# Two-layer trunk of RMS-normed feed-forwards with recurrent and spatial token mixing

A Trainium2 kernel in raw Bass, and a series of changes to it. Each change is traced through the code, then its result is given.

The kernel keeps 520 tokens feature-major in `x` and streams 128-row weight units through four `raw` slots. The scalar queue cuts each unit and each activation tile into a high part and the vector queue into a low part, and `acc` on the tensor queue sums three products per k tile, mostly into one of two `main` PSUM pairs. The vector queue evacuates each group and raises `evac`, while `aux` takes the norm sums, the recurrent gates and the spatial products. The gpsimd queue adds the squares for the norms, computes the convolution of the eight sample columns and loads each layer's parameters. All order between queues comes from counted semaphores such as `unit`, `evac`, `ssum_s`, `st1`, `cs_s` and `hf_s`.

## The inputs

The reference program's inputs, by name, type and shape:

~~~text
x_prompt: float32 [1, 512, 1024]
x_sample: float32 [8, 1, 1024]
state_h: float32 [2, 8, 512]
state_conv: float32 [2, 8, 3, 512]
p_prompt: float32 [2, 1, 512, 256]
p_sample: float32 [2, 8, 1, 256]
n_ffn1: float32 [2, 1024]
w_ffn1_gate: float32 [2, 1024, 2816]
w_ffn1_up: float32 [2, 1024, 2816]
w_ffn1_down: float32 [2, 2816, 1024]
n_mix: float32 [2, 1024]
w_in: float32 [2, 1024, 2048]
ln_v_g: float32 [2, 512]
ln_v_b: float32 [2, 512]
w_s: float32 [2, 8, 128, 128]
b_s: float32 [2, 8, 128]
conv_w: float32 [2, 4, 512]
conv_b: float32 [2, 512]
w_r: float32 [2, 8, 64, 64]
b_r: float32 [2, 512]
w_i: float32 [2, 8, 64, 64]
b_i: float32 [2, 512]
lam: float32 [2, 512]
w_out: float32 [2, 1024, 1024]
n_ffn2: float32 [2, 1024]
w_ffn2_gate: float32 [2, 1024, 2816]
w_ffn2_up: float32 [2, 1024, 2816]
w_ffn2_down: float32 [2, 2816, 1024]
n_ple: float32 [2, 1024]
w_ple_gate: float32 [2, 1024, 1024]
w_ple_proj: float32 [2, 256, 1024]
n_final: float32 [1024]
~~~

## The kernel

This version passes the check below. Parts that the changes do not touch are left out, as marked.

~~~python
from contextlib import ExitStack
import concourse.bass as bass
from concourse import mybir
F32 = mybir.dt.float32
F32R = mybir.dt.float32r
ALU = mybir.AluOpType
ACT = mybir.ActivationFunctionType
P = 128
DEPTH, SEQ, NSAMP, DM, DFF, PLE = 2, 512, 8, 1024, 2816, 256
WA = WB = 512
CONV = 4
CHUNK = 128
HD = 64
TOK = SEQ + NSAMP
HALF = TOK // 2
XT = DM // P
MT = WA // P
NCH = SEQ // CHUNK
EPS = 1e-6
LRU_C = 8.0
FFN_CHUNKS = (8, 8, 6)
assert sum(FFN_CHUNKS) * P == DFF
SLOTS = 4
UNIT = 8 * P
AHEAD = 3
V_AFTER = 3
FFN_UNITS = sum(2 * t + XT for t in FFN_CHUNKS)
U_F1 = 0
U_XR = U_F1 + FFN_UNITS
U_GT = U_XR + MT
U_V = U_GT + V_AFTER
U_U = U_GT + 2 * MT
U_OUT = U_U + MT
U_F2 = U_OUT + XT
U_PP = U_F2 + FFN_UNITS
U_PG = U_PP + XT // 2
UNITS = U_PG + XT
TOTAL = DEPTH * UNITS
G_F1 = 0
G_XR = G_F1 + FFN_UNITS
G_GT = G_XR + MT
G_U = G_GT + MT
G_OUT = G_U + MT
G_F2 = G_OUT + XT
G_PP = G_F2 + FFN_UNITS
G_PG = G_PP + XT // 2
GROUPS = G_PG + XT
HT0 = sum(FFN_CHUNKS)
HT = 2 * HT0 + XT
FS_MIX = 2 * MT
FS = 2 * HT0 + FS_MIX + XT
def gate_unit(m):
    return U_GT + m if m < V_AFTER else U_V + MT + m - V_AFTER
V_G = 0
V_GF = V_G + DEPTH * 4 * XT
V_LAM = V_GF + XT
V_BR = V_LAM + DEPTH * MT
V_BI = V_BR + DEPTH * MT
V_CW = V_BI + DEPTH * MT
V_CB = V_CW + DEPTH * MT * CONV
V_W00 = V_CB + DEPTH * MT
V_B00 = V_W00 + DEPTH * MT
V_LG = V_B00 + DEPTH * MT
V_LB = V_LG + DEPTH * MT
NV = V_LB + DEPTH * MT
S_H, S_C, S_HS, S_CS = 0, 1, 4, 4 + NSAMP
NS = S_CS + 3 * NSAMP
def main_slot(g):
    layer, k = divmod(g, GROUPS)
    return (g + layer + (k >= G_GT + V_AFTER)) % 2
def trunk(nc, weights, x_in, p_in, vecs_in, ln_in, bs_in, ws_in, bd_in, sc_in, sh_in,
          y_out, st_out, v_out):
    ctx = ExitStack()
    with ctx:
        def sb(name, shape, dt=F32):
            return ctx.enter_context(nc.sbuf_tensor(name, shape, dt))
        def sem(name):
            return ctx.enter_context(nc.semaphore(name))
# ... lines 79 to 101 left out
        def region(at, *dims):
            n = 1
            for d in dims:
                n *= d
            v = mix[:, at:at + n]
            return (v if len(dims) == 1 else v.rearrange("p (a b) -> p a b", a=dims[0])), at + n
        XRW = TOK + CONV - 1
# ... lines 109 to 112 left out
        praw, _ = region(at, 2, TOK)
        vt, at = region(at, NCH + 1, WA)
        rs = sb("rs", [P, 3, TOK])
        rs_sum = rs[:, 2, :]
        def sq(n):
            return rs[:, n % 2, :]
        SUMS = XT - 2
        VN = 2 * (NCH + 1) + 1 + (NCH + 1)
        def vn_tile(t):
            return 2 * (NCH + 1) + 1 + t + 1
        Y_DVE = XT - 2
        CS_STEPS = 2 * CONV - 1
        LAM_STEPS = 25
# ... lines 126 to 133 left out
        main = [ctx.enter_context(nc.psum_tensor(f"main{i}", [P, 2, 512], F32)) for i in range(2)]
        aux = [ctx.enter_context(nc.psum_tensor(f"aux{i}", [P, 2, 512], F32)) for i in range(2)]
# ... lines 136 to 194 left out
        def pair(ps):
            return ps[:, :, 0:HALF]
        def halves(ap):
            return ap.rearrange("p (a b) -> p a b", a=2)
        def T(k):
            return tmp[:, k, :]
        def xparts(l):
            return parts[l % 2]
        def hparts(l):
            return parts[1 - l % 2]
        lru = [T(4), T(5), xr[:, 0, CONV - 1:XRW], xr[:, 1, CONV - 1:XRW]]
        def gain(stat, o):
            return vecs[:, V_G + stat * XT + o:V_G + stat * XT + o + 1]
        def vec(base, layer, m):
            c = base + layer * MT + m
            return vecs[:, c:c + 1]
        def used(n):
            if isinstance(n, int) and U_PP <= n % UNITS < U_PG:
                return 2 * PLE
            return UNIT
        block = ctx.enter_context(nc.Block())
        @block.sync
        def _(sp):
            sp.dma_start(vecs[:, :], vecs_in).then_inc(vec_s, 16)
            sp.dma_start(raw[:, 0, :], weights[0, :, :]).then_inc(raw_in[0], 16)
            for o in range(XT):
                sp.dma_start(x[:, o, :], x_in[:, o, :]).then_inc(x_in_s[o], 16)
            for n in range(1, SLOTS):
                sp.dma_start(raw[:, n, :], weights[n, :, :]).then_inc(raw_in[n], 16)
            with sp.Fori(1, TOTAL // SLOTS) as i:
                for s in range(SLOTS):
                    sp.wait_ge(wlo, i * SLOTS + (s - SLOTS + 1))
                    sp.dma_start(raw[:, s, :].rearrange("p (a n) -> p a n", a=1),
                                 weights[bass.ds(i * SLOTS + s, 1), :, :].rearrange("a p n -> p a n")
                                 ).then_inc(raw_in[s], 16)
            sp.wait_ge(stc, DEPTH * MT * 2)
            sp.wait_ge(pst, DEPTH * MT * 3)
            sp.dma_start(st_out, states[:, :, :, :].rearrange("p l m n -> p (l m n)")).then_inc(out_s, 16)
            for o in range(XT):
                if o < Y_DVE:
                    sp.wait_ge(y_s, o + 1)
                else:
                    sp.wait_ge(y_p, o - Y_DVE + 1)
                sp.dma_start(y_out[:, o, :], x[:, o, :]).then_inc(out_s, 16)
            sp.wait_ge(out_s, 16 * (1 + XT))
        @block.gpsimd
        def _(pool):
# ... lines 242 to 250 left out
            def load_layer(l):
                if l > 0:
                    pool.wait_ge(hlo, HT * l - HT + HT0 + XT)
                    pool.wait_ge(sg_ev, 2 * MT * l)
                    pool.wait_ge(stc, MT * 2 * l)
                    pool.wait_ge(pst, MT * 3 * l)
                pool.dma_start(ln[:, :, :], ln_in[l]).then_inc(par_s, 16)
                pool.dma_start(bs[:, :, :], bs_in[l]).then_inc(par_s, 16)
                pool.dma_start(ws[:, :, :], ws_in[l]).then_inc(par_s, 16)
                pool.dma_start(sconv[:, :, :, :].rearrange("p m k b -> p (m k b)"), sc_in[l]).then_inc(par_s, 16)
                pool.dma_start(sh0[:, :, :].rearrange("p m b -> p (m b)"), sh_in[l]).then_inc(par_s, 16)
                for q in range(2):
                    for j in range(2):
                        pool.dma_start(bd[HD * j:HD * j + HD, q, :, HD * j:HD * j + HD],
                                       bd_in[l, j, q]).then_inc(par_s, 16)
                pool.wait_ge(par_s, 9 * 16 * (l + 1))
                pool.affine_select(out=ws[:, :, :], in_=ws[:, :, :], compare_op=ALU.is_ge, fill=0.0,
                                   base=0, pattern=[[0, 2 * MT], [1, CHUNK]],
                                   channel_multiplier=-1).then_inc(mask_s, 1)
            def sums(stat):
                for o in range(1, XT - 1):
                    n = stat * XT + o
                    pool.wait_ge(sq_s, n + 1)
                    if o == 1:
                        if stat:
                            pool.wait_ge(st1, stat)
                        pool.tensor_tensor(rs_sum, sq(n - 1), sq(n), ALU.add).then_inc(ssum_s, 1)
                    else:
                        pool.wait_ge(ssum_s, stat * SUMS + o - 1)
                        pool.tensor_tensor(rs_sum, rs_sum, sq(n), ALU.add).then_inc(ssum_s, 1)
            def conv_states(l):
                for m in range(MT):
                    c = l * MT + m
                    pool.wait_ge(evac, l * GROUPS + G_XR + m + 1)
                    xs = xr[:, m % 2, SEQ + CONV - 1:XRW]
                    def cw(k):
                        return vecs[:, V_CW + c * CONV + k:V_CW + c * CONV + k + 1]
                    pool.tensor_scalar(xc[:, m, SEQ:TOK], sconv[:, m, 0, :], cw(0), vec(V_CB, l, m),
                                       ALU.mult, ALU.add).then_inc(cs_s, 1)
                    for k in range(1, CONV):
                        pool.wait_ge(cs_s, c * CS_STEPS + 2 * k - 1)
                        pool.tensor_scalar(tap, sconv[:, m, k, :] if k < CONV - 1 else xs, cw(k), None,
                                           ALU.mult).then_inc(cs_s, 1)
                        pool.wait_ge(cs_s, c * CS_STEPS + 2 * k)
                        pool.tensor_tensor(xc[:, m, SEQ:TOK], xc[:, m, SEQ:TOK], tap, ALU.add).then_inc(cs_s, 1)
                    pool.tensor_copy(states[:, l, m, S_C:S_C + 3], xr[:, m % 2, SEQ:SEQ + 3]).then_inc(pst, 1)
                    pool.tensor_copy(states[:, l, m, S_CS:S_CS + 2 * NSAMP],
                                     sconv[:, m, 1:3, :].rearrange("p k b -> p (k b)")).then_inc(pst, 1)
                    pool.tensor_copy(states[:, l, m, S_CS + 2 * NSAMP:NS],
                                     xr[:, m % 2, SEQ + 3:SEQ + 3 + NSAMP]).then_inc(pst, 1)
            sums(0)
            load_layer(0)
            for l in range(DEPTH):
                sums(4 * l + 1)
                conv_states(l)
                S = slice(P - 32, P)
                pool.wait_ge(vn, VN * l + vn_tile(NCH))
                pool.tensor_tensor(ln[S, 0, :], vt[S, NCH, :], ln[S, 0, :], ALU.mult).then_inc(vp, 1)
                pool.wait_ge(vp, 2 * l + 1)
                pool.tensor_tensor(ln[S, 0, :], ln[S, 0, :], ln[S, 1, :], ALU.add).then_inc(vp, 1)
                pool.wait_ge(vp, 2 * l + 2)
                pool.dma_start(v_out[l, :, :], ln[P - NSAMP:P, 0, :]).then_inc(v_st, 16)
                pool.wait_ge(v_st, 16 * (l + 1))
                pool.wait_ge(sg, MT * (l + 1))
                pool.dma_start(praw, p_in[l]).then_inc(p_s, 16)
                sums(4 * l + 2)
                if l + 1 < DEPTH:
                    load_layer(l + 1)
                sums(4 * l + 3)
                sums(4 * l + 4)
            pool.wait_ge(rb_s, 4 * DEPTH + 1)
            for o in range(Y_DVE, XT):
                pool.wait_ge(yg, o + 1)
                pool.tensor_tensor(x[:, o, :], proj[:, o, :], rstd_b[:, :], ALU.mult).then_inc(y_p, 1)
        @block.tensor
        def _(pe):
            def acc(ps, s, kts, hi, lo, order=None, k_wait=None, stop=None, mids=None, col0=0):
                order = order or range(kts)
                order = list(order)
                for a, k in enumerate(order):
                    if k_wait is not None:
                        k_wait(a)
                    w = slice(col0 + k * P, col0 + (k + 1) * P)
                    for b, (ww, xx) in enumerate(((w_hi, hi), (w_hi, lo), (w_lo, hi))):
                        for q in range(2):
                            last = pe.matmul(ps[:, q, 0:HALF], ww[:, s, w], xx[:, k, q * HALF:(q + 1) * HALF],
                                             start=(a == 0 and b == 0), stop=(a == kts - 1 and b == 2))
                    if mids and a in mids:
                        mids[a]()
                return last
            def weights_in(n):
                pe.wait_ge(wlo, n + 1)
            def free_main(G, first_after_v=0, layer=0):
                if first_after_v == 1:
                    pe.wait_ge(evac, G)
                elif first_after_v == 2:
                    pe.wait_ge(v_ev, (NCH + 1) * (layer + 1))
                else:
                    if not (isinstance(G, int) and G < 2):
                        pe.wait_ge(evac, G - 1)
            def stat1(stat):
                if stat == 0:
                    pe.wait_ge(const_s, 7)
                pe.wait_ge(ssum_s, SUMS * (stat + 1))
                for q in range(2):
                    pe.matmul(aux[1][:, q, 0:HALF], ones[:, :], rs_sum[:, q * HALF:(q + 1) * HALF],
                              start=True, stop=False)
                pe.wait_ge(sq_s, XT * (stat + 1))
                for q in range(2):
                    last = pe.matmul(aux[1][:, q, 0:HALF], ones[:, :], sq(XT - 1)[:, q * HALF:(q + 1) * HALF],
                                     start=False, stop=True)
                last.then_inc(st1, 1)
            def ffn(l, which, u0, g0):
                stat = 4 * l + 2 * which
                n, G, h = l * UNITS + u0, l * GROUPS + g0, l * HT + which * (HT0 + XT)
                for c, tiles in enumerate(FFN_CHUNKS):
                    def up(n, G, par, first=False):
                        for j in range(2 * 2):
                            weights_in(n + j)
                            free_main(G + j)
                            kw, mids = None, None
                            if first and j == 0:
                                kw = lambda a: pe.wait_ge(xlo, XT * stat + a + 1)
                                mids = {6: lambda: stat1(stat)}
                            acc(main[(par + j) % 2], j, XT, *xparts(l), k_wait=kw,
                                mids=mids).then_inc(unit, 1)
                    par = main_slot(G)
                    start = 0
                    if c == 0:
                        up(n, G, par, True)
                        start = 1
                    with pe.Fori(start, tiles // 2) as i:
                        up(i * 4 + n, i * 4 + G, par)
                    n, G, h = n + 2 * tiles, G + 2 * tiles, h + tiles
                    with pe.Fori(0, 2) as i:
                        for j in range(4):
                            weights_in(i * 4 + (n + j))
                            free_main(i * 4 + (G + j))
                            kw = None
                            if j == 0:
                                kw = lambda a: pe.wait_ge(hlo, h - tiles + a + 1)
                            acc(main[(par + j) % 2], j, tiles, *hparts(l), k_wait=kw).then_inc(unit, 1)
                    n, G = n + XT, G + XT
            def lru_gates(l, m):
                pe.wait_ge(conv_s, (CONV - 1) * (l * MT + m + 1))
                pe.wait_ge(cs_s, CS_STEPS * (l * MT + m + 1))
                if m == 0:
                    pe.wait_ge(par_s, 9 * 16 * (l + 1))
                    pe.wait_ge(rt_s, l + 1)
                    pe.wait_ge(bs_s, MT * (l + 1))
                else:
                    pe.wait_ge(ri_ev, 2 * (l * MT + m))
                for g in range(2):
                    for q in range(2):
                        last = pe.matmul(aux[g][:, q, 0:HALF], bd[:, g, m, :],
                                         xc[:, m, q * HALF:(q + 1) * HALF], start=True, stop=True)
                last.then_inc(ri, 1)
            for l in range(DEPTH):
                N, G0 = l * UNITS, l * GROUPS
# ... lines 410 to 412 left out
                for m in range(MT):
                    n, G = N + U_XR + m, G0 + G_XR + m
                    weights_in(n)
                    free_main(G)
                    kw, mids = None, None
                    if m == 0:
                        kw = lambda a: pe.wait_ge(xlo, XT * stat + a + 1)
                        mids = {6: lambda: stat1(stat)}
                    if m == 3:
                        mids = {6: lambda: lru_gates(l, 0)}
                    acc(main[main_slot(G)], m, XT, x_hi, x_lo, k_wait=kw, mids=mids).then_inc(unit, 1)
                    if m == 2:
                        pe.wait_ge(rb_s, stat + 1)
                        for t in range(NCH + 1):
                            c = t * P if t < NCH else TOK - P
                            last = pe.matmul(aux[0][:, 0, t:t + 1], rstd_b[:, c:c + P], ident[:, 0:1],
                                             start=True, stop=True)
                        last.then_inc(tm, 1)
                        pe.wait_ge(mask_s, l + 1)
                        for t in range(MT):
                            for j in range(2):
                                last = pe.matmul(aux[0][HD * j:HD * (j + 1), 1, t * CHUNK:(t + 1) * CHUNK],
                                                 ones[:, 0:HD], ws[:, 2 * t + j, :], start=True, stop=True)
                        last.then_inc(rsum, 1)
                def output_gate(m):
                    n, G = N + gate_unit(m), G0 + G_GT + m
                    weights_in(n)
                    free_main(G, first_after_v=m - V_AFTER + 1 if m >= V_AFTER else 0, layer=l)
                    acc(main[main_slot(G)], n % SLOTS, XT, x_hi, x_lo,
                        mids={4: lambda: lru_gates(l, m + 1)} if m < V_AFTER else None).then_inc(unit, 1)
                for m in range(V_AFTER):
                    output_gate(m)
                pe.wait_ge(ri_ev, 2 * MT * (l + 1))
                pe.wait_ge(evac, G0 + G_GT + V_AFTER - 1)
                vs = main[main_slot(G0 + G_GT + V_AFTER) ^ 1][:, 0, :]
                for u in range(MT):
                    weights_in(N + U_V + u)
                    for kk in range(2):
                        k = 2 * u + kk
                        for b, (ww, xx) in enumerate(((w_hi, x_hi), (w_hi, x_lo), (w_lo, x_hi))):
                            for t in range(NCH + 1):
                                c = t * P if t < NCH else TOK - P
                                last = pe.matmul(vbank[t] if t < NCH else vs, xx[:, k, c:c + P],
                                                 ww[:, (U_V + u) % SLOTS, kk * WA:(kk + 1) * WA],
                                                 start=(k == 0 and b == 0), stop=(k == XT - 1 and b == 2))
                    last.then_inc(unit, 1)
                for m in range(V_AFTER, MT):
                    output_gate(m)
                for m in range(MT):
                    n, G = N + U_U + m, G0 + G_U + m
                    weights_in(n)
                    free_main(G, first_after_v=MT - V_AFTER + m + 1, layer=l)
                    acc(main[main_slot(G)], m, XT, x_hi, x_lo).then_inc(unit, 1)
                    if m == 0:
                        pe.wait_ge(vn, VN * l + vn_tile(NCH))
                    if m >= 2:
                        pe.wait_ge(sg_ev, 2 * (l * MT + m - 1))
                    for c in range(NCH):
# ... lines 471 to 474 left out
                    pe.matmul(aux[m % 2][:, 1, 0:NSAMP], vt[:, NCH, m * P:(m + 1) * P],
                              ident[:, P - NSAMP:P], start=True, stop=True).then_inc(sg, 1)
                n, G, par = N + U_OUT, G0 + G_OUT, main_slot(G0 + G_OUT)
                with pe.Fori(0, 2) as i:
# ... lines 479 to 504 left out
                for j in range(XT):
                    weights_in(n + j)
                    free_main(G + j)
                    acc(main[main_slot(G + j)], j % SLOTS, XT, x_hi, x_lo,
                        k_wait=(lambda a: pe.wait_ge(xlo, XT * stat + a + 1)) if j == 0 else None).then_inc(unit, 1)
            stat1(4 * DEPTH)
        @block.scalar
        def _(act):
            def hi(n, s, wait_used=True):
                if isinstance(n, int) and n >= TOTAL:
                    return
                act.wait_ge(raw_in[s], (n + (SLOTS - s)) * (16 // SLOTS))
                if wait_used and n >= SLOTS:
                    act.wait_ge(unit, n - (SLOTS - 1))
                c = used(n)
                act.activation(w_hi[:, s, 0:c], raw[:, s, 0:c], ACT.Copy).then_inc(whi, 1)
            def prep(stat, o, wait, ready=None):
                n = stat * XT + o
                wait()
                if stat < 4 * DEPTH:
                    act.activation(xparts(stat // 4)[0][:, o, :], x[:, o, :], ACT.Copy,
                                   scale=gain(stat, o)).then_inc(xhi, 1)
                if o >= 2:
                    act.wait_ge(ssum_s, stat * SUMS + max(1, o - 2))
                act.activation(sq(n), x[:, o, :], ACT.Square).then_inc(sq_s, 1)
                if stat == 4 * DEPTH:
                    act.activation(proj[:, o, :], x[:, o, :], ACT.Copy,
                                   scale=vecs[:, V_GF + o:V_GF + o + 1]).then_inc(yg, 1)
            tables = [0]
            def table(func):
                if tables[0]:
                    act.wait_ge(table_s, tables[0])
                act.activation(scratch, eps, func).then_inc(table_s, 1)
                tables[0] += 1
            def root(stat):
                act.wait_ge(st1, stat + 1)
                act.activation(halves(rstd_b[:, :]), pair(aux[1]), ACT.Sqrt, scale=1.0 / DM, bias=eps).then_inc(std_s, 1)
            def function(G, func, src, dst):
                act.wait_ge(evac, G + 1)
                act.activation(dst, src, func).then_inc(f_s, 1)
            def split_hi(l, count, k):
                act.wait_ge(hf_s, count)
                act.activation(hparts(l)[0][:, bass.ds(k, 1), :], tmp[:, 3:4, :], ACT.Copy).then_inc(hhi, 1)
            def ffn(l, which, u0, g0):
                stat = 4 * l + 2 * which
                n, G, h = l * UNITS + u0, l * GROUPS + g0, l * HT + which * (HT0 + XT)
                root(stat)
                for c, tiles in enumerate(FFN_CHUNKS):
                    with act.Fori(0, tiles // 2) as i:
                        for j in range(2):
                            function(i * 4 + (G + 2 * j), ACT.Silu, T(0), T(1))
                            hi(i * 4 + (n + 2 * j + AHEAD), (2 * j + AHEAD) % 4, False)
                            split_hi(l, i * 2 + (h + j + 1), i * 2 + j)
                            hi(i * 4 + (n + 2 * j + 1 + AHEAD), (2 * j + 1 + AHEAD) % 4, False)
                    n, G, h = n + 2 * tiles, G + 2 * tiles + XT, h + tiles
                    if l == 0 and which == 0 and c == 0:
                        act.wait_ge(lamv, 1)
                        act.activation(lt[:, 1, :], lt[:, 0, :], ACT.Exp).then_inc(lama, 1)
                    for o in range(XT):
                        if c == 2:
                            prep(stat + 1, o, lambda: act.wait_ge(evac, l * GROUPS + g0 + FFN_UNITS - XT + o + 1))
                        hi(n + o + AHEAD, (o + AHEAD) % 4)
                    n += XT
            act.wait_ge(vec_s, 16)
            hi(0, 0)
            for o in range(XT):
                prep(0, o, lambda: act.wait_ge(x_in_s[o], 16))
            for n in range(1, AHEAD):
                hi(n, n)
            act.wait_ge(const_s, 7)
            for l in range(DEPTH):
                N, G0 = l * UNITS, l * GROUPS
                ffn(l, 0, U_F1, G_F1)
                root(4 * l + 1)
                def lru_sigmoids(m):
                    c = l * MT + m
                    act.wait_ge(ri, c + 1)
                    act.activation(halves(T(m)), pair(aux[0]), ACT.Sigmoid, bias=vec(V_BR, l, m)).then_inc(ri_ev, 1)
                    if m >= 2:
                        act.wait_ge(ix_s, c - 1)
                    act.activation(halves(sq(m)), pair(aux[1]), ACT.Sigmoid, bias=vec(V_BI, l, m)).then_inc(ri_ev, 1)
                def cut_y(count, src, k):
                    act.wait_ge(hf_s, count)
                    act.activation(hparts(l)[0][:, k, :], src, ACT.Copy).then_inc(hhi, 1)
                for m in range(MT):
                    act.wait_ge(evac, G0 + G_XR + m + 1)
                    c = l * MT + m
                    act.activation(xc[:, m, 0:SEQ], xr[:, m % 2, 0:SEQ], ACT.Identity, bias=vec(V_CB, l, m),
                                   scale=vecs[:, V_CW + c * CONV:V_CW + c * CONV + 1]).then_inc(ca_s, 1)
                    hi(N + U_XR + m + AHEAD, (U_XR + m + AHEAD) % SLOTS, False)
                for m in range(V_AFTER):
# ... lines 596 to 608 left out
                for m in range(MT):
                    act.wait_ge(lw, 3 * (l * MT + m + 1))
                    act.activation(lru[m], lru[m], ACT.Sqrt).then_inc(lr, 1)
                hi(N + U_V + AHEAD + 1, (U_V + AHEAD + 1) % SLOTS)
                hi(N + U_V + AHEAD + 2, (U_V + AHEAD + 2) % SLOTS)
                table(ACT.Gelu_apprx_tanh)
                act.wait_ge(rt_s, l + 1)
                act.wait_ge(unit, N + U_V + MT)
                vs = main[main_slot(G0 + G_GT + V_AFTER) ^ 1][:, 0, :]
                for t in range(NCH + 1):
                    act.activation(vt[:, t, :], vbank[t] if t < NCH else vs, ACT.Gelu_apprx_tanh,
                                   scale=rstd_t[:, t:t + 1]).then_inc(v_ev, 1)
                table(ACT.Sqrt)
                hi(N + U_U + 1, (U_U + 1) % SLOTS)
                act.wait_ge(vn, VN * l + 2 * (NCH + 1))
                act.activation(vstd, mv[:, :, 1], ACT.Sqrt, bias=eps).then_inc(va, 1)
                for m in range(V_AFTER):
                    function(G0 + G_GT + m, ACT.Gelu_apprx_tanh, gt[:, m, :], gt[:, m, :])
                for m in range(V_AFTER):
                    cut_y(l * HT + HT0 + m + 1, lru[m], MT + m)
                for m in range(V_AFTER, MT):
                    function(G0 + G_GT + m, ACT.Gelu_apprx_tanh, gt[:, m, :], gt[:, m, :])
                    hi(N + U_U + 2, (U_U + 2) % SLOTS)
                    cut_y(l * HT + HT0 + m + 1, lru[m], MT + m)
                for m in range(MT):
                    function(G0 + G_U + m, ACT.Gelu_apprx_tanh, T(0), T(1))
                    cut_y(l * HT + HT0 + MT + m + 1, T(3), m)
                    hi(N + U_U + m + AHEAD, (m + AHEAD) % 4)
                table(ACT.Sqrt)
                for o in range(XT):
                    prep(4 * l + 2, o, lambda: act.wait_ge(evac, G0 + G_OUT + o + 1))
                    hi(N + U_OUT + o + AHEAD, (o + AHEAD) % 4)
                act.wait_ge(p_s, 16 * (l + 1))
                act.activation(pe_hi[:, :, :].rearrange("p a b -> p (a b)"),
                               praw.rearrange("p a b -> p (a b)"), ACT.Copy).then_inc(p_a, 1)
                ffn(l, 1, U_F2, G_F2)
                for u in range(4):
                    hi(N + U_PP + u + AHEAD, (u + AHEAD) % 4)
                    if u % 2 == 0:
                        act.wait_ge(unit, N + U_PP + u + 1)
                        for o in range(2):
                            act.activation(halves(proj[:, 2 * u + o, :]), pair(aux[o]), ACT.Copy).then_inc(pp_ev, 1)
                root(4 * l + 3)
                for o in range(XT):
# ... lines 653 to 661 left out
        def _(dve):
            def lo(n, s):
                if isinstance(n, int) and n >= TOTAL:
                    return
                dve.wait_ge(whi, n + 1)
                c = used(n)
                dve.tensor_tensor(w_lo[:, s, 0:c], raw[:, s, 0:c], w_hi[:, s, 0:c], ALU.subtract).then_inc(wlo, 1)
            def x_lo(stat, o):
                dve.wait_ge(xhi, stat * XT + o + 1)
                hi_, lo_ = xparts(stat // 4)
                dve.scalar_tensor_tensor(lo_[:, o, :], x[:, o, :], gain(stat, o), hi_[:, o, :],
                                         ALU.mult, ALU.subtract).then_inc(xlo, 1)
            def rstd(stat):
                dve.wait_ge(std_s, stat + 1)
                dve.reciprocal(rstd_b[:, :], rstd_b[:, :]).then_inc(rb_s, 1)
                dve.wait_ge(rb_s, stat + 1)
            def scaled(dst, g, sem_, u=None):
                dve.tensor_tensor(halves(dst), pair(main[g]), halves(rstd_b[:, :]), ALU.mult).then_inc(sem_, 1)
            def split_lo(l, count, k):
                dve.wait_ge(hhi, count)
                hi_, lo_ = hparts(l)
                dve.tensor_tensor(lo_[:, bass.ds(k, 1), :], tmp[:, 3:4, :], hi_[:, bass.ds(k, 1), :],
                                  ALU.subtract).then_inc(hlo, 1)
            def softplus():
                step = [0]
                def lam(ins):
                    step[0] += 1
                    ins.then_inc(lamv, 1)
                    dve.wait_ge(lamv, step[0])
                L = vecs[:, V_LAM:V_LAM + DEPTH * MT]
# ... lines 692 to 707 left out
            def ffn(l, which, u0, g0):
                stat = 4 * l + 2 * which
                n, G, h, g = l * UNITS + u0, l * GROUPS + g0, l * HT + which * (HT0 + XT), l * FS + which * (HT0 + FS_MIX)
                par = main_slot(G)
                rstd(stat)
                for c, tiles in enumerate(FFN_CHUNKS):
                    with dve.Fori(0, tiles // 2) as i:
                        for j in range(2):
                            dve.wait_ge(unit, i * 4 + (n + 2 * j + 1))
                            dve.tensor_tensor(halves(T(0)), pair(main[par]), halves(rstd_b[:, :]), ALU.mult).then_inc(evac, 1)
                            dve.wait_ge(evac, i * 4 + (G + 2 * j + 1))
                            lo(i * 4 + (n + 2 * j + AHEAD), (2 * j + AHEAD) % 4)
                            dve.wait_ge(unit, i * 4 + (n + 2 * j + 2))
                            dve.tensor_tensor(halves(T(2)), pair(main[1 - par]), halves(rstd_b[:, :]), ALU.mult).then_inc(evac, 1)
                            dve.wait_ge(evac, i * 4 + (G + 2 * j + 2))
                            dve.wait_ge(f_s, i * 2 + (g + j + 1))
                            dve.tensor_tensor(T(3), T(1), T(2), ALU.mult).then_inc(hf_s, 1)
                            split_lo(l, i * 2 + (h + j + 1), i * 2 + j)
                            lo(i * 4 + (n + 2 * j + 1 + AHEAD), (2 * j + 1 + AHEAD) % 4)
                    n, G, h, g = n + 2 * tiles, G + 2 * tiles, h + tiles, g + tiles
                    if l == 0 and which == 0 and c == 0:
                        softplus()
                    for o in range(XT):
                        dve.wait_ge(unit, n + o + 1)
                        dve.scalar_tensor_tensor(halves(x[:, o, :]), pair(main[(par + o) % 2]), 0.5,
                                                 halves(x[:, o, :]), ALU.mult, ALU.add).then_inc(evac, 1)
                        if c == 2:
                            x_lo(stat + 1, o)
                        lo(n + o + AHEAD, (o + AHEAD) % 4)
                    n, G = n + XT, G + XT
            dve.wait_ge(vec_s, 16)
            lo(0, 0)
            for o in range(XT):
                dve.wait_ge(x_in_s[o], 16)
                x_lo(0, o)
            for n in range(1, AHEAD):
                lo(n, n)
            dve.wait_ge(const_s, 7)
            for l in range(DEPTH):
                N, G0 = l * UNITS, l * GROUPS
                ffn(l, 0, U_F1, G_F1)
                rstd(4 * l + 1)
                def step(ins, sem_, count):
                    ins.then_inc(sem_, 1)
                    dve.wait_ge(sem_, count)
                def conv(m):
                    c, b = l * MT + m, m % 2
                    dve.wait_ge(ca_s, c + 1)
                    for k in range(1, CONV):
                        q = V_CW + c * CONV + k
                        step(dve.scalar_tensor_tensor(xc[:, m, 0:SEQ], xr[:, b, k:k + SEQ], vecs[:, q:q + 1],
                                                      xc[:, m, 0:SEQ], ALU.mult, ALU.add),
                             conv_s, c * (CONV - 1) + k)
                def i_x(m):
                    c = l * MT + m
                    dve.wait_ge(ri_ev, 2 * c + 2)
                    dve.tensor_tensor(xc[:, m, :], sq(m), xc[:, m, :], ALU.mult).then_inc(ix_s, 1)
                dve.wait_ge(par_s, 9 * 16 * (l + 1))
                for m in range(MT):
                    c = l * MT + m
                    b = m % 2
                    dve.wait_ge(unit, N + U_XR + m + 1)
                    if c >= 2:
                        dve.wait_ge(pst, 3 * (c - 1))
                    scaled(xr[:, b, CONV - 1:XRW], main_slot(G0 + G_XR + m), evac)
                    dve.wait_ge(evac, G0 + G_XR + m + 1)
                    lo(N + U_XR + m + AHEAD, (m + AHEAD) % SLOTS)
                    conv(m)
                    if m == 2:
                        dve.wait_ge(tm, l + 1)
                        dve.tensor_copy(rstd_t, aux[0][:, 0, 0:NCH + 1]).then_inc(rt_s, 1)
                        dve.wait_ge(rsum, l + 1)
                        for t in range(MT):
                            dve.scalar_tensor_tensor(bs[:, t, :], aux[0][:, 1, t * CHUNK:(t + 1) * CHUNK],
                                                     vec(V_LB, l, t), bs[:, t, :], ALU.mult, ALU.add).then_inc(bs_s, 1)
                for m in range(V_AFTER):
                    dve.wait_ge(unit, N + gate_unit(m) + 1)
                    scaled(gt[:, m, :], main_slot(G0 + G_GT + m), evac)
                    lo(N + gate_unit(m) + AHEAD, (gate_unit(m) + AHEAD) % SLOTS)
# ... lines 787 to 812 left out
                vdone = [VN * l]
                def vstep(ins, wait=True):
                    vdone[0] += 1
                    ins.then_inc(vn, 1)
                    if wait:
                        dve.wait_ge(vn, vdone[0])
# ... lines 819 to 822 left out
                lo(N + U_U + 1, (U_U + 1) % SLOTS)
                dve.wait_ge(va, l + 1)
                vstep(dve.reciprocal(vrstd, vstd))
                for t in range(NCH + 1):
                    vstep(dve.tensor_scalar(vt[:, t, :], vt[:, t, :], mv[:, t, 0:1], vrstd[:, t:t + 1],
                                            ALU.subtract, ALU.mult), wait=False)
                def y_b(m):
                    count = l * HT + HT0 + m + 1
                    dve.wait_ge(f_s, l * FS + HT0 + m + 1)
                    dve.tensor_tensor(lru[m], lru[m], gt[:, m, :], ALU.mult).then_inc(hf_s, 1)
                    dve.wait_ge(hhi, count)
                    hi_, lo_ = hparts(l)
                    dve.tensor_tensor(lo_[:, MT + m, :], lru[m], hi_[:, MT + m, :], ALU.subtract).then_inc(hlo, 1)
                for m in range(V_AFTER):
                    y_b(m)
                for m in range(V_AFTER, MT):
                    dve.wait_ge(unit, N + gate_unit(m) + 1)
                    scaled(gt[:, m, :], main_slot(G0 + G_GT + m), evac)
                    lo(N + U_U + 2, (U_U + 2) % SLOTS)
                    y_b(m)
                for m in range(MT):
                    c = l * MT + m
                    dve.wait_ge(unit, N + U_U + m + 1)
                    scaled(T(0), main_slot(G0 + G_U + m), evac)
                    dve.wait_ge(sg, c + 1)
                    dve.scalar_tensor_tensor(T(2)[:, 0:SEQ].rearrange("p (n i) -> p n i", n=NCH),
                                             aux[m % 2][:, 0, :].rearrange("p (n i) -> p n i", n=NCH), vec(V_LG, l, m),
                                             bs[:, m:m + 1, :].broadcast_to([P, NCH, CHUNK]),
                                             ALU.mult, ALU.add).then_inc(sg_ev, 1)
                    step(dve.tensor_scalar(T(2)[:, SEQ:TOK], aux[m % 2][:, 1, 0:NSAMP], vec(V_LG, l, m),
                                           vec(V_LB, l, m), ALU.mult, ALU.add), vfm, c + 1)
                    step(dve.tensor_scalar(T(2)[:, SEQ:TOK], T(2)[:, SEQ:TOK], vec(V_W00, l, m), vec(V_B00, l, m),
                                           ALU.mult, ALU.add), sg_ev, 2 * c + 2)
                    dve.wait_ge(f_s, l * FS + HT0 + MT + m + 1)
                    dve.tensor_tensor(T(3), T(1), T(2), ALU.mult).then_inc(hf_s, 1)
                    split_lo(l, l * HT + HT0 + MT + m + 1, m)
                    lo(N + U_U + m + AHEAD, (m + AHEAD) % SLOTS)
                for o in range(XT):
                    dve.wait_ge(unit, N + U_OUT + o + 1)
                    dve.tensor_tensor(halves(x[:, o, :]), pair(main[main_slot(G0 + G_OUT + o)]),
                                      halves(x[:, o, :]), ALU.add).then_inc(evac, 1)
                    x_lo(4 * l + 2, o)
                    lo(N + U_OUT + o + AHEAD, (o + AHEAD) % 4)
                dve.wait_ge(p_a, l + 1)
# ... lines 867 to 869 left out
                for u in range(4):
                    dve.wait_ge(unit, N + U_PP + u + 1)
                    for o in range(2 if u % 2 else 0):
                        dve.tensor_copy(halves(proj[:, 2 * u + o, :]),
                                        pair(main[(main_slot(G0 + G_PP) + o) % 2])).then_inc(evac, 1)
                    lo(N + U_PP + u + AHEAD, (u + AHEAD) % SLOTS)
                rstd(4 * l + 3)
# ... lines 877 to 899 left out
    def put(block):
        nonlocal at
        out[at, :, :block.shape[1]] = block
        at += 1
    def columns(a, o, k0, kn):
        return a[k0 * P:(k0 + kn) * P, o * P:(o + 1) * P].reshape(kn, P, P).transpose(1, 0, 2).reshape(P, kn * P)
    def ffn(gate, up, down):
        f = 0
        for tiles in FFN_CHUNKS:
            for k in range(f, f + tiles):
                put(columns(gate, k, 0, XT))
                put(columns(up, k, 0, XT))
            for o in range(XT):
                put(columns(down, o, f, tiles))
            f += tiles
# ... lines 915 to 937 left out
def kernel(**inputs):
# ... lines 939 to 942 left out
    def feature_tiles(v):
        return np.moveaxis(v.reshape(*v.shape[:-1], v.shape[-1] // P, P), -1, 0)
    def tokens(prompt, sample, tiles):
        rows = np.concatenate([prompt, sample], 0)
        return np.ascontiguousarray(rows.T.reshape(tiles, P, TOK).transpose(1, 0, 2))
    def per_head(v):
        return feature_tiles(np.repeat(v, HD, axis=1))
# ... lines 950 to 973 left out
    for name in arrays:
        args.append(nc.dram_tensor(name + "_dram", arrays[name].shape, F32, kind="ExternalInput").ap())
    for name, shape in outs.items():
        args.append(nc.dram_tensor(name + "_out", shape, F32, kind="ExternalOutput").ap())
# ... lines 978 to 988 left out
~~~

## The check

Each version is built for the chip and then run in the instruction-level simulator with its race detector on. The run must end, and the outputs must be finite and agree with the reference within bounds. A version can fail by a data race (a PSUM bank conflict among them), a semaphore race, a deadlock, NaN or inf, wrong values, a read of memory that it has not written, or a refusal by the build. The simulator fills memory that was never written with NaN and refuses most reads of bytes that still belong to an earlier tile.

## Change 1, to the kernel above

~~~diff
--- before.py
+++ after.py
@@ -461,7 +461,7 @@
                 for m in range(MT):
                     n, G = N + U_U + m, G0 + G_U + m
                     weights_in(n)
-                    free_main(G, first_after_v=MT - V_AFTER + m + 1, layer=l)
+                    free_main(G)
                     acc(main[main_slot(G)], m, XT, x_hi, x_lo).then_inc(unit, 1)
                     if m == 0:
                         pe.wait_ge(vn, VN * l + vn_tile(NCH))
~~~

The tensor queue's loop over the U groups now calls `free_main(G)` with its default arguments, so the wait for `m == 0` becomes `evac` at `G - 1` in place of `v_ev`. Two things are to be checked: whether every Gelu read of `vs` ends before group `m == 0` writes `main[main_slot(G)]`, and whether the groups with `m >= 1` start only once their `main` slot is evacuated.

In layer 0 `main_slot(75)` is 0, so `vs`, taken with `^ 1`, is the first bank of `main[1]`. U group `m == 0` is G = 76 and `main_slot(76)` is 1, so its `start=True` matmuls write that bank. The fifth Gelu on the scalar queue reads `vs` and raises `v_ev`. The group now waits for `evac` at 75, the evacuation of gate 2, which `output_gate(3)` has already awaited. `weights_in(n)` counts a subtraction for unit 80, whose high part, `hi(N + U_V + AHEAD + 2, (U_V + AHEAD + 2) % SLOTS)`, is issued ahead of the Gelu loop. The wait on `vn` stands behind this `acc`.

Groups 1 to 3 passed 3, 4 and 5, which already took the last branch of `free_main`. G = 77 waits for `evac` at 76, gate 3, the last user of `main[0]`; these groups hold.

Nothing orders group 0 after the Gelu of `vs`. The Trainium skill's page "PSUM — Partial Sum Buffer" states that two engines on one bank and quadrant collide, reads included.

Verdict: it fails with a data race.

Result: the version failed with a data race.

~~~text
PsumBankConflict: PSUM bank conflict (core 0): PE WRITE(main1) and the earlier Activation READ(main1) both use PSUM bank 2, partitions 0-31, and nothing orders them: the earlier instruction is Activation instruction #190 and engine PE is only synchronized with Activation instructions through #184. Two engines may not access one 2048-byte PSUM bank within the same 32-partition quadrant at the same time, reads included and whether or not their bytes overlap (here partitions 0-127 on Activation and 0-127 on PE): the bank is one single-ported RAM per partition and the hardware does not arbitrate. On trn2 the NEFF runs to completion and NRT reports TRAINIUM_NC_ERROR_TYPE_PSUM_COLLISION (NRT_EXEC_COMPLETED_WITH_ERR, code 1004), a colliding read can return corrupted data and a colliding Activation or DVE write is mostly dropped; measured for every pairing of a PE write, an Activation read or write and a DVE read or write in one block, clean across quadrants and across banks. Order the two with a semaphore wait, or put them on different banks. (neuron-cc's scheduler fences such pairs, in a pass concourse does not run; Tile serializes the accesses to each PSUM bank.)
[cut]
~~~

## Change 2, to the kernel above

~~~diff
--- before.py
+++ after.py
@@ -417,11 +417,11 @@
                     kw, mids = None, None
                     if m == 0:
                         kw = lambda a: pe.wait_ge(xlo, XT * stat + a + 1)
-                        mids = {6: lambda: stat1(stat)}
+                        mids = {7: lambda: stat1(stat)}
                     if m == 3:
                         mids = {6: lambda: lru_gates(l, 0)}
                     acc(main[main_slot(G)], m, XT, x_hi, x_lo, k_wait=kw, mids=mids).then_inc(unit, 1)
-                    if m == 2:
+                    if m == 1:
                         pe.wait_ge(rb_s, stat + 1)
                         for t in range(NCH + 1):
                             c = t * P if t < NCH else TOK - P
@@ -439,7 +439,7 @@
                     weights_in(n)
                     free_main(G, first_after_v=m - V_AFTER + 1 if m >= V_AFTER else 0, layer=l)
                     acc(main[main_slot(G)], n % SLOTS, XT, x_hi, x_lo,
-                        mids={4: lambda: lru_gates(l, m + 1)} if m < V_AFTER else None).then_inc(unit, 1)
+                        mids={6: lambda: lru_gates(l, m + 1)} if m < V_AFTER else None).then_inc(unit, 1)
                 for m in range(V_AFTER):
                     output_gate(m)
                 pe.wait_ge(ri_ev, 2 * MT * (l + 1))
~~~

In the tensor queue, `stat1` moves behind the last k of the first XR group, the `tm` and `rsum` matmuls follow `m == 1`, and the output gates call `lru_gates` at k 6. Two things are to be checked: whether the matmuls into `aux[0]` follow its earlier reads and the final `rstd_b`, and whether no wait in the moved calls depends on work queued behind it.

The `tm` matmuls read `rstd_b` and write `aux[0]` behind `pe.wait_ge(rb_s, stat + 1)`. That count is the reciprocal of `rstd(4 * l + 1)`, which waits for the Sqrt of `root(4 * l + 1)`. The previous layer's last readers of `aux[0]`, the vector queue's `aux[m % 2]` reads and the scalar queue's `pair(aux[o])` copies, stand ahead of those two instructions, and the Trainium skill's page "PSUM — Partial Sum Buffer" calls both queues strict FIFO. The next writer, `lru_gates(l, 0)` under `m == 3`, still awaits `rt_s` and `bs_s`.

Between k 6 and k 7 of the first group lies one wait, `xlo` at `XT * stat + 8`. It rests on `prep` and on `sums`, which ask `st1` only for the preceding stat, so `stat1` does not block itself. `rb_s` needs the `st1` issued in group 0, and `mask_s` of layer 1 needs layer 0 counts.

In `output_gate` no wait or increment lies between k 4 and k 6. The awaited `ri_ev` concerns tile m, whose matmuls were issued in the preceding group. Every wait can be met.

Verdict: it passes the check.

Result: the version passed the check.

## Change 3, to the kernel above

~~~diff
--- before.py
+++ after.py
@@ -351,14 +351,16 @@
             def stat1(stat):
                 if stat == 0:
                     pe.wait_ge(const_s, 7)
-                pe.wait_ge(ssum_s, SUMS * (stat + 1))
+                final = stat == 4 * DEPTH
+                pe.wait_ge(ssum_s, SUMS * (stat + 1) - (1 if final else 0))
                 for q in range(2):
-                    pe.matmul(aux[1][:, q, 0:HALF], ones[:, :], rs_sum[:, q * HALF:(q + 1) * HALF],
-                              start=True, stop=False)
-                pe.wait_ge(sq_s, XT * (stat + 1))
-                for q in range(2):
-                    last = pe.matmul(aux[1][:, q, 0:HALF], ones[:, :], sq(XT - 1)[:, q * HALF:(q + 1) * HALF],
-                                     start=False, stop=True)
+                    last = pe.matmul(aux[1][:, q, 0:HALF], ones[:, :], rs_sum[:, q * HALF:(q + 1) * HALF],
+                                     start=True, stop=not final)
+                if final:
+                    pe.wait_ge(sq_s, XT * (stat + 1))
+                    for q in range(2):
+                        last = pe.matmul(aux[1][:, q, 0:HALF], ones[:, :], sq(XT - 1)[:, q * HALF:(q + 1) * HALF],
+                                         start=False, stop=True)
                 last.then_inc(st1, 1)
             def ffn(l, which, u0, g0):
                 stat = 4 * l + 2 * which
@@ -371,6 +373,7 @@
                             kw, mids = None, None
                             if first and j == 0:
                                 kw = lambda a: pe.wait_ge(xlo, XT * stat + a + 1)
+                            if first and j == (stat == 0):
                                 mids = {6: lambda: stat1(stat)}
                             acc(main[(par + j) % 2], j, XT, *xparts(l), k_wait=kw,
                                 mids=mids).then_inc(unit, 1)
~~~

`stat1` now reduces `rs_sum` alone except at the final stat, which keeps the `sq(XT - 1)` matmuls and awaits one `ssum_s` count fewer; for stat 0 it moves to the second group. Two things are to be checked: whether `rs_sum` holds all `XT` squares when a non-final `stat1` reads it, and whether the final `ssum_s` count covers every addition into `rs_sum`.

In `sums` the loop `for o in range(1, XT - 1)` runs o = 1 to 6. Its first addition takes squares 0 and 1, and the sixth takes square 6, so `rs_sum` holds seven of eight squares. A non-final `stat1` now reads only `rs_sum`, so square 7 is missing from every such norm. That gives wrong values, but a comparison needs the outputs of an ended run.

The final stat is 8, with `SUMS` = 6. Its additions raise `ssum_s` from 48 to 54. The new wait asks for 6 * 9 - 1 = 53, which the addition for o = 5 reaches. The gpsimd queue's addition for o = 6 waits for `stat * SUMS + o - 1`, also 53, and then writes `rs_sum` in place.

Thus one count releases both the tensor queue's matmuls that read `rs_sum` and the addition that rewrites it. The wait on `sq_s` stands behind those matmuls, and the addition waits for no matmul of this `stat1`. The read and the write are unordered: a data race on `rs`.

Verdict: it fails with a data race.

Result: the version failed with a data race.

~~~text
RaceCondition: Single-core race (core 0)
WRITE(rs) without proper synchronization with prior op READ(rs) which is PE instruction #15939, but this WRITE is only synchronized with PE instructions through #15890.
Prior Instruction I-9744 :  PE Matmult wait:S[ssum_s]>=53 out=[dt.float32@aux1_set:[[1024, 128], [1, 260]]] in=[dt.float32@rs_set+1040:[[1560, 128], [1, 260]], dt.float32@ones_set:[[128, 128], [1, 128]]] start_tensor_calc=True stop_tensor_calc=False tile_size=(128, 128) tile_position=(0, 0) 
Current Instruction I-482 :  PL TensorTensor wait:S[ssum_s]>=53 out=[dt.float32@rs_set+1040:[[1560, 128], [1, 520]]] in=[dt.float32@rs_set+1040:[[1560, 128], [1, 520]], dt.float32@rs_set:[[1560, 128], [1, 520]]] op=AluOpType.add  update:S[ssum_s]++1
~~~

## Change 4, to the kernel above

~~~diff
--- before.py
+++ after.py
@@ -393,7 +393,7 @@
                     n, G = n + XT, G + XT
             def lru_gates(l, m):
                 pe.wait_ge(conv_s, (CONV - 1) * (l * MT + m + 1))
-                pe.wait_ge(cs_s, CS_STEPS * (l * MT + m + 1))
+                pe.wait_ge(cs_s, CONV * (l * MT + m + 1))
                 if m == 0:
                     pe.wait_ge(par_s, 9 * 16 * (l + 1))
                     pe.wait_ge(rt_s, l + 1)
~~~

The wait on `cs_s` in `lru_gates` now asks for `CONV * (l * MT + m + 1)` in place of `CS_STEPS * (l * MT + m + 1)`. Two things are to be checked: whether that count implies that the last addition into `xc[:, m, SEQ:TOK]` has completed, and whether the function's other waits order the `conv_states` writes of tile m before the matmuls that read them.

For each tile `conv_states` raises `cs_s` once for the first product and twice for each k = 1 to 3, seven in all, which is `CS_STEPS`. In layer 0, tile 2 owns counts 15 to 21, and count 21 is its last addition into `xc[:, m, SEQ:TOK]`. `lru_gates(l, 2)` now asks for 4 * 3 = 12, the k = 2 addition of tile 1. It says nothing about tile 2.

The other waits there are `conv_s` at 9, which covers the vector queue's columns 0 to 511, and `ri_ev` at 4, the sigmoids of tile 1. Ahead of them, `output_gate(1)` waits for `evac` at 72. The vector queue raises it at XR tile 3, behind `dve.wait_ge(pst, 3 * (c - 1))` at 6, which covers tiles 0 and 1 of the gpsimd queue and stops there. Tile 0 is covered likewise through `rt_s`, raised behind `pst` at 3, and tile 1 through `ri_ev` at 2, since the scalar queue's loop over the XR tiles has by then awaited `evac` at 72.

The matmul with q = 1 reads columns 260 to 519 of tile 2, including the eight sample columns. No wait orders the gpsimd additions into them first: a data race on `xc`.

Verdict: it fails with a data race.

Result: the version failed with a data race.

~~~text
RaceCondition: Single-core race (core 0)
READ(mix) without proper synchronization with prior op WRITE(mix) which is Pool instruction #61, but this READ is only synchronized with Pool instructions through #54.
Prior Instruction I-235 :  PL TensorTensor wait:S[cs_s]>=20 out=[dt.float32@mix_set+1552:[[7766, 128], [1, 8]]] in=[dt.float32@mix_set+1552:[[7766, 128], [1, 8]], dt.float32@small_set+50:[[64, 128], [1, 8]]] op=AluOpType.add  update:S[cs_s]++1
Current Instruction I-2332 :  PE Matmult out=[dt.float32@aux0_set+512:[[1024, 128], [1, 260]]] in=[dt.float32@mix_set+1300:[[7766, 128], [1, 260]], dt.float32@bd_set+256:[[1024, 128], [1, 128]]] start_tensor_calc=True stop_tensor_calc=True tile_size=(128, 128) tile_position=(0, 0) 
~~~

## Change 5, to the kernel above

~~~diff
--- before.py
+++ after.py
@@ -47,6 +47,7 @@
 GROUPS = G_PG + XT
 HT0 = sum(FFN_CHUNKS)
 HT = 2 * HT0 + XT
+Y_ORDER = (MT, MT + 1, 0, MT + 2, 1, MT + 3, 2, 3)
 FS_MIX = 2 * MT
 FS = 2 * HT0 + FS_MIX + XT
 def gate_unit(m):
@@ -116,7 +117,7 @@
         rs_sum = rs[:, 2, :]
         def sq(n):
             return rs[:, n % 2, :]
-        SUMS = XT - 2
+        SUMS = XT - 1
         VN = 2 * (NCH + 1) + 1 + (NCH + 1)
         def vn_tile(t):
             return 2 * (NCH + 1) + 1 + t + 1
@@ -212,6 +213,17 @@
             if isinstance(n, int) and U_PP <= n % UNITS < U_PG:
                 return 2 * PLE
             return UNIT
+        def sums(eng, stat):
+            for o in range(1, XT - 1 if stat == 4 * DEPTH else XT):
+                n = stat * XT + o
+                eng.wait_ge(sq_s, n + 1)
+                if o == 1:
+                    if stat:
+                        eng.wait_ge(st1, stat)
+                    eng.tensor_tensor(rs_sum, sq(n - 1), sq(n), ALU.add).then_inc(ssum_s, 1)
+                else:
+                    eng.wait_ge(ssum_s, stat * SUMS + o - 1)
+                    eng.tensor_tensor(rs_sum, rs_sum, sq(n), ALU.add).then_inc(ssum_s, 1)
         block = ctx.enter_context(nc.Block())
         @block.sync
         def _(sp):
@@ -267,17 +279,6 @@
                 pool.affine_select(out=ws[:, :, :], in_=ws[:, :, :], compare_op=ALU.is_ge, fill=0.0,
                                    base=0, pattern=[[0, 2 * MT], [1, CHUNK]],
                                    channel_multiplier=-1).then_inc(mask_s, 1)
-            def sums(stat):
-                for o in range(1, XT - 1):
-                    n = stat * XT + o
-                    pool.wait_ge(sq_s, n + 1)
-                    if o == 1:
-                        if stat:
-                            pool.wait_ge(st1, stat)
-                        pool.tensor_tensor(rs_sum, sq(n - 1), sq(n), ALU.add).then_inc(ssum_s, 1)
-                    else:
-                        pool.wait_ge(ssum_s, stat * SUMS + o - 1)
-                        pool.tensor_tensor(rs_sum, rs_sum, sq(n), ALU.add).then_inc(ssum_s, 1)
             def conv_states(l):
                 for m in range(MT):
                     c = l * MT + m
@@ -298,10 +299,9 @@
                                      sconv[:, m, 1:3, :].rearrange("p k b -> p (k b)")).then_inc(pst, 1)
                     pool.tensor_copy(states[:, l, m, S_CS + 2 * NSAMP:NS],
                                      xr[:, m % 2, SEQ + 3:SEQ + 3 + NSAMP]).then_inc(pst, 1)
-            sums(0)
             load_layer(0)
             for l in range(DEPTH):
-                sums(4 * l + 1)
+                sums(pool, 4 * l + 1)
                 conv_states(l)
                 S = slice(P - 32, P)
                 pool.wait_ge(vn, VN * l + vn_tile(NCH))
@@ -313,11 +313,11 @@
                 pool.wait_ge(v_st, 16 * (l + 1))
                 pool.wait_ge(sg, MT * (l + 1))
                 pool.dma_start(praw, p_in[l]).then_inc(p_s, 16)
-                sums(4 * l + 2)
+                sums(pool, 4 * l + 2)
                 if l + 1 < DEPTH:
                     load_layer(l + 1)
-                sums(4 * l + 3)
-                sums(4 * l + 4)
+                sums(pool, 4 * l + 3)
+                sums(pool, 4 * l + 4)
             pool.wait_ge(rb_s, 4 * DEPTH + 1)
             for o in range(Y_DVE, XT):
                 pool.wait_ge(yg, o + 1)
@@ -568,10 +568,12 @@
             act.wait_ge(vec_s, 16)
             hi(0, 0)
             for o in range(XT):
-                prep(0, o, lambda: act.wait_ge(x_in_s[o], 16))
-            for n in range(1, AHEAD):
-                hi(n, n)
-            act.wait_ge(const_s, 7)
+                act.wait_ge(x_in_s[o], 16)
+                act.activation(parts[0][0][:, o, :], x[:, o, :], ACT.Copy, scale=gain(0, o)).then_inc(xhi, 1)
+            hi(1, 1)
+            for o in range(XT):
+                prep(0, o, lambda: None)
+            hi(2, 2)
             for l in range(DEPTH):
                 N, G0 = l * UNITS, l * GROUPS
                 ffn(l, 0, U_F1, G_F1)
@@ -624,16 +626,15 @@
                 act.activation(vstd, mv[:, :, 1], ACT.Sqrt, bias=eps).then_inc(va, 1)
                 for m in range(V_AFTER):
                     function(G0 + G_GT + m, ACT.Gelu_apprx_tanh, gt[:, m, :], gt[:, m, :])
-                for m in range(V_AFTER):
-                    cut_y(l * HT + HT0 + m + 1, lru[m], MT + m)
+                hi(N + U_U + 2, (U_U + 2) % SLOTS)
                 for m in range(V_AFTER, MT):
                     function(G0 + G_GT + m, ACT.Gelu_apprx_tanh, gt[:, m, :], gt[:, m, :])
-                    hi(N + U_U + 2, (U_U + 2) % SLOTS)
-                    cut_y(l * HT + HT0 + m + 1, lru[m], MT + m)
-                for m in range(MT):
-                    function(G0 + G_U + m, ACT.Gelu_apprx_tanh, T(0), T(1))
-                    cut_y(l * HT + HT0 + MT + m + 1, T(3), m)
-                    hi(N + U_U + m + AHEAD, (m + AHEAD) % 4)
+                for a, k in enumerate(Y_ORDER):
+                    if k < MT:
+                        function(G0 + G_U + k, ACT.Gelu_apprx_tanh, T(0), T(1))
+                    cut_y(l * HT + HT0 + a + 1, T(3) if k < MT else lru[k - MT], k)
+                    if k < MT:
+                        hi(N + U_U + k + AHEAD, (k + AHEAD) % 4)
                 table(ACT.Sqrt)
                 for o in range(XT):
                     prep(4 * l + 2, o, lambda: act.wait_ge(evac, G0 + G_OUT + o + 1))
@@ -740,8 +741,9 @@
             for o in range(XT):
                 dve.wait_ge(x_in_s[o], 16)
                 x_lo(0, o)
-            for n in range(1, AHEAD):
-                lo(n, n)
+            lo(1, 1)
+            sums(dve, 0)
+            lo(2, 2)
             dve.wait_ge(const_s, 7)
             for l in range(DEPTH):
                 N, G0 = l * UNITS, l * GROUPS
@@ -771,9 +773,9 @@
                         dve.wait_ge(pst, 3 * (c - 1))
                     scaled(xr[:, b, CONV - 1:XRW], main_slot(G0 + G_XR + m), evac)
                     dve.wait_ge(evac, G0 + G_XR + m + 1)
+                    conv(m)
                     lo(N + U_XR + m + AHEAD, (m + AHEAD) % SLOTS)
-                    conv(m)
-                    if m == 2:
+                    if m == 1:
                         dve.wait_ge(tm, l + 1)
                         dve.tensor_copy(rstd_t, aux[0][:, 0, 0:NCH + 1]).then_inc(rt_s, 1)
                         dve.wait_ge(rsum, l + 1)
~~~

The change moves stat 0's sums to the vector queue, adds the last square to all but the final sum, reorders the scalar queue's start and its `cut_y` calls by `Y_ORDER`, and takes `tm` at `m == 1`. Two things are to be checked: whether `stat1` counts each square once under reachable `ssum_s` counts, and whether `cut_y` and the vector queue pair `hf_s` and `hhi` tile by tile.

For a non-final stat `sums` makes seven additions, through square 7, and the untouched `stat1` still adds `sq(XT - 1)`, so that square counts twice. The final stat makes six, reaching 56 + 6 = 62, while `stat1` waits for 63, which never comes. As to pairing, every `cut_y` now follows gate 3's `function`, which needs `evac` at 76; the vector queue raises that behind `y_b(0)`, which waits for `hhi` from the first `cut_y`. That is a circle.

These faults lie later than the scalar queue's start. There the new loop writes `parts[0][0][:, o, :]` and raises `xhi`. Then `prep(0, o, lambda: None)` passes `if stat < 4 * DEPTH:` and writes the same tile again, since `xparts(0)` is `parts[0]`. `x_lo(0, 0)` reads tile 0 once `xhi` is 1, and between the two writes of that tile the scalar queue waits only on `x_in_s` and `raw_in`, never on `xlo`.

The second write is unordered against that read: a data race. Its bytes are equal, but `xhi` reaches 16, so `x_lo(1, o)` is released before its tile is cut.

Verdict: it fails with a data race.

Result: the version failed with a data race.

~~~text
RaceCondition: Single-core race (core 0)
WRITE(part0_hi) without proper synchronization with prior op READ(part0_hi) which is DVE instruction #2, but this WRITE is only synchronized with DVE instructions through #0.
Prior Instruction I-11486 : DVE TensorScalarPtr wait:S[xhi]>=1 out=[dt.float32r@part0_lo_set:[[4160, 128], [1, 520]]] in=[dt.float32@x_set:[[4160, 128], [1, 520]], dt.float32@vecs_set:[[168, 128], [1, 1]], dt.float32r@part0_hi_set:[[4160, 128], [1, 520]]] op0=AluOpType.mult reverse0=False op1=AluOpType.subtract reverse1=False apply_transpose=False is_tensor_scalar_addr=False is_scalar_tensor_tensor=True is_tensor_tensor_scan=False negate_second_output=False  update:S[xlo]++1
[cut]
~~~
